# A change to a kernel

A Trainium2 kernel in Tile. Each change is traced through the code before it is run; then its result is given, and at the end why.

## The inputs

From the reference program:

~~~python
D_MODEL = 1024
BATCH = 1
SEQ = 1024
DEPTH = 1
CHUNK = 64
D_MIX = D_MODEL
RET_WIDTH = D_MIX // 2
RET_HEADS = 4
RET_DK = RET_WIDTH // RET_HEADS
RET_DV = RET_WIDTH // RET_HEADS
ROPE_BASE = 10000.0
GLA_WIDTH = D_MIX - RET_WIDTH
GLA_HEADS = 4
GLA_KEY_WIDTH = GLA_WIDTH // 2
GLA_DK = GLA_KEY_WIDTH // GLA_HEADS
GLA_DV = GLA_WIDTH // GLA_HEADS
GLA_GATE_RANK = 16
GLA_GATE_TAU = 16.0
D_FF = 4 * D_MODEL
LN_EPS = 1e-5
DEEPNORM_ALPHA = (2.0 * DEPTH) ** 0.25
DEEPNORM_BETA = (8.0 * DEPTH) ** -0.25
IN_SPLITS = (RET_WIDTH, RET_WIDTH, RET_WIDTH, RET_WIDTH,
             GLA_KEY_WIDTH, GLA_KEY_WIDTH, GLA_WIDTH, GLA_WIDTH, GLA_GATE_RANK)
D_IN_PROJ = sum(IN_SPLITS)
VALUE_SLOTS = (2, 6)
_first_inputs = first_inputs
_narrow_inputs = first_inputs
MEM_LEN = 256
D_MIX_2 = D_MODEL
SSD_WIDTH = D_MIX_2 // 2
SSD_HEAD_DIM = 64
SSD_HEADS = SSD_WIDTH // SSD_HEAD_DIM
SSD_GROUPS = 2
SSD_HEADS_PER_GROUP = SSD_HEADS // SSD_GROUPS
SSD_STATE = 128
SSD_CONV = 4
def setup_inputs(seed=0):
    out = dict(first_inputs(seed))
    for name, value in second_inputs(seed + 1).items():
        if name != "x":
            out[name + "_2"] = value
    return out
def setup_inputs(seed=0):
    import zlib
    import numpy as np
    out = dict(_drawn_inputs(seed))
    spreads = {}
    factors = {}
    for name, (base, spread) in spreads.items():
        noise = np.random.default_rng([zlib.crc32(name.encode()), seed]).standard_normal(out[name].shape)
        drawn = base * np.exp(spread * noise) if base else spread * noise
        out[name] = jnp.asarray(drawn.astype(out[name].dtype))
    for name, factor in factors.items():
        out[name] = (out[name] * factor).astype(out[name].dtype)
    return out
~~~

## The kernel

This version passes the check below. Parts that the changes do not touch are left out, as marked.

~~~python
import numpy as _np
import concourse.bass as bass
import concourse.tile as tile
from concourse import mybir
F32 = mybir.dt.float32
F32R = mybir.dt.float32r
I32 = mybir.dt.int32
ACTF = mybir.ActivationFunctionType
ALU = mybir.AluOpType
PSUM = bass.MemoryType.PSUM
DRAM = bass.MemoryType.DRAM
S = 1024
D = 1024
FF = 4096
NB = 8
# ... lines 16 to 18 left out
RSQRT = (-3.8583171367645264, 6.076014518737793, -5.060410022735596, 2.843571186065674)
class Net:
    def __init__(self, tc, ctx, I, O):
        self.tc, self.nc, self.I, self.O = tc, tc.nc, I, O
# ... lines 23 to 25 left out
        self.pool = e(tc.tile_pool(name="big", bufs=1))
        self.dp = e(tc.tile_pool(name="dram", bufs=1, space=DRAM))
        self.pp = e(tc.tile_pool(name="ps", bufs=1, space=PSUM))
# ... lines 29 to 36 left out
    def const(self, shape, name, src, dt=F32):
        t = self.cp.tile(shape, dt, name=name)
        self.nc.sync.dma_start(out=t, in_=src)
        return t
    BUFS = dict(U=4, X=8, H=8, W=8, S=6, half=6, ev=4, bc=3)
    def page(self, tag, dt=F32, shape=None):
        self.n += 1
        return self.low.get(tag, self.pool).tile(shape or [128, 1024], dt, tag=tag, bufs=self.BUFS[tag], name=f"{tag}{self.n}")
    def small(self, shape, dt=F32, tag="sm", bufs=8):
        self.n += 1
        return self.pool.tile(shape, dt, tag=tag, bufs=bufs, name=f"{tag}{self.n}")
    def ev(self):
        return self.small([128, 512], tag="ev", bufs=self.BUFS["ev"])
    def half(self, shape=None, dt=F32):
        return self.small(shape or [128, 512], dt, tag="half", bufs=self.BUFS["half"])
    def ps(self, tag="mm", shape=None):
        self.n += 1
        return self.pp.tile(shape or [128, 1024 if tag == "sc" else 512], F32, tag=tag, bufs=2, name=f"ps{self.n}")
    def dram(self, shape, name):
        return self.dp.tile(shape, F32, name=name)
    def bcast(self, row):
        t = self.small([128, 1024], tag="bc", bufs=self.BUFS["bc"])
        self.nc.sync.dma_start(out=t, in_=row.partition_broadcast(128))
        return t
    def pvec(self, name):
        o, n = PV[name]
        return self.cv[:, o:o + n]
# ... lines 64 to 74 stand in the diff
            in_=src[r0:r0 + 128 * kt, c0:c0 + C].rearrange("(k p) c -> p k c", p=128))
        if gate is not None:
            self.nc.gpsimd.tensor_tensor(out=sv, in0=sv, in1=gate, op=ALU.mult)
# ... lines 78 to 88 stand in the diff
        n = len(L)
        mm = self.nc.tensor.matmul
        for k in range(n):
            (lh, ll), (rh, rl) = L[k], R[k]
# ... lines 93 to 97 left out
    def act_lhs(self, T, t):
        sl = slice(t % 4 * 128, t % 4 * 128 + 128)
        return [(T[t // 4][0][:, k, sl], T[t // 4][1][:, k, sl]) for k in range(8)]
    def rsqrt(self, v, n):
        nc = self.nc
        c0, c1, c2, c3 = RSQRT
        y = self.small([128, 8])[:, 0:n]
        w = self.small([128, 16], tag="rs", bufs=4)
# ... lines 106 to 108 left out
        if n == 1:
            ts(out=t, in0=y, scalar1=y, scalar2=v, op0=ALU.mult, op1=ALU.mult)
            ts(out=p, in0=t, scalar1=c0, scalar2=t, op0=ALU.add, op1=ALU.mult)
# ... lines 112 to 114 left out
        else:
            nc.vector.tensor_tensor(out=t, in0=y, in1=y, op=ALU.mult)
            nc.vector.tensor_tensor(out=t, in0=t, in1=v, op=ALU.mult)
            stt(out=p, in0=t, scalar=c0, in1=t, op0=ALU.add, op1=ALU.mult)
            stt(out=p, in0=p, scalar=c1, in1=t, op0=ALU.add, op1=ALU.mult)
# ... lines 120 to 130 stand in the diff
        nc.vector.tensor_scalar(out=v, in0=mv[:, 1:2], scalar1=EPS, scalar2=None, op0=ALU.add)
        r = self.rsqrt(v, 1)
        if act:
            nc.vector.tensor_scalar(out=v, in0=mv[:, 0:1], scalar1=-1.0, scalar2=r, op0=ALU.mult, op1=ALU.mult)
# ... lines 135 to 141 stand in the diff
            for j in range(4):
# ... lines 143 to 158 stand in the diff
    def new_T(self):
        return [self.page_pair() for _ in range(2)]
    def page_pair(self):
        return tuple(self.page("U", F32R, [128, 8, 512]) for _ in range(2))
    def modulation(self):
        nc, I = self.nc, self.I
        c = self.pvec("c")
        sc = self.cp.tile([128, 8], F32, name="silu_c")
        th = self.small([128, 8])
        nc.scalar.activation(out=th, in_=c, func=ACTF.Tanh, scale=0.5)
# ... lines 169 to 172 left out
    def mod_first(self, j, name, plus):
        nc = self.nc
        w = [self.page("U", F32, [128, 4, 1024]) for _ in range(2)]
        KD = 6
        acc = w[0][:, 0, :]
        for k in range(8):
            nc.sync.dma_start(out=w[k // 4][:, k % 4, :],
                              in_=self.I["w_ada"][128 * k:128 * k + 128, j * 1024:(j + 1) * 1024])
            if k == 0:
                nc.vector.tensor_scalar(out=acc, in0=acc, scalar1=self.silu_c[:, 0:1], scalar2=None, op0=ALU.mult)
            elif k < KD:
                nc.vector.scalar_tensor_tensor(out=acc, in0=w[k // 4][:, k % 4, :], scalar=self.silu_c[:, k:k + 1], in1=acc,
# ... lines 185 to 187 left out
        ps = self.ps("tr")
        for f in range(8):
            fs = slice(128 * f, 128 * f + 128)
            nc.tensor.matmul(out=ps[:, f:f + 1], lhsT=acc[:, fs], rhs=self.ones[:, 0:1], start=True, stop=False)
# ... lines 192 to 198 left out
    def mod_acc(self, j):
        nc = self.nc
        acc = self.page("bc")
# ... lines 202 to 211 left out
        return acc
    def mod_feat(self, j, name, plus=0.0):
        nc = self.nc
        acc = yield from self.mod_acc(j)
        ps = self.ps("tr")
        for k in range(8):
            nc.tensor.matmul(out=ps[:, k:k + 1], lhsT=acc[:, k * 128:(k + 1) * 128], rhs=self.ones[:, 0:1],
                             start=True, stop=True)
        m = self.cp.tile([128, 8], F32, name=name)
        nc.vector.scalar_tensor_tensor(out=m, in0=ps[:, 0:8], scalar=plus, in1=self.pvec("b_ada")[:, 8 * j:8 * j + 8],
                                       op0=ALU.add, op1=ALU.add)
        self.mod[name] = m
    def mod_row(self, j, name):
        nc = self.nc
        acc = yield from self.mod_acc(j)
        g = self.small([128, 1024], tag="bc", bufs=self.BUFS["bc"])
        nc.sync.dma_start(out=g[0:1, :], in_=self.I["b_ada"][0:1, j * 1024:(j + 1) * 1024])
        for h in range(2):
            ps = self.ps()
            sl = slice(512 * h, 512 * h + 512)
            nc.tensor.matmul(out=ps[0:1, :], lhsT=self.ones[:, 0:1], rhs=acc[:, sl], start=True, stop=True)
            nc.vector.tensor_tensor(out=g[0:1, sl], in0=ps[0:1, :], in1=g[0:1, sl], op=ALU.add)
        d = self.dram([1, 1024], name)
# ... lines 235 to 238 left out
        yield from self.mod_feat(3, "shift2")
        yield from self.mod_row(2, "gate1")
        yield from self.mod_row(5, "gate2")
    def normalize4(self, ys):
# ... lines 243 to 249 stand in the diff
        v = self.small([128, 8])
        nc.vector.tensor_scalar(out=v[:, 0:4], in0=mv[:, :, 1], scalar1=EPS, scalar2=None, op0=ALU.add)
        r = self.rsqrt(v[:, 0:4], 4)
        nc.vector.scalar_tensor_tensor(out=v[:, 4:8], in0=mv[:, :, 0], scalar=-1.0, in1=r, op0=ALU.mult, op1=ALU.mult)
        for t, y in enumerate(ys):
            nc.scalar.activation(out=y, in_=y, func=ACTF.Identity, scale=r[:, t:t + 1], bias=v[:, 4 + t:5 + t])
    def first_norm(self, x):
# ... lines 257 to 268 left out
        T = self.new_T()
        sc, sh = self.mod["scale1"], self.mod["shift1"]
        for h in range(2):
            if h:
                self.normalize4(xs[4:])
            for k in range(8):
# ... lines 275 to 277 left out
                full = self.half()
                hi, lo = T[h][0][:, k, :], T[h][1][:, k, :]
                if k % 4 == 3:
                    nc.scalar.activation(out=full, in_=ps, func=ACTF.Identity, scale=sc[:, k:k + 1], bias=sh[:, k:k + 1])
                    nc.scalar.copy(out=hi, in_=full)
# ... lines 283 to 301 left out
def _rows(ap, t):
    return ap[t * 128:(t + 1) * 128, :]
class Mix1(Net):
    def feat_out(self, T, W, m, h, ps_tag="mm"):
        ps = self.ps(ps_tag)
        self.mm3(ps, [(a[:, m], b[:, m]) for a, b in W], self.act_rhs(T, h))
        return ps
    def tok_out(self, T, W, t, C=512, ps_tag="mm"):
        ps = self.ps(ps_tag)
        self.mm3(ps[:, 0:C], self.act_lhs(T, t), W)
        return ps
    def gla_proj(self, T):
        nc, I = self.nc, self.I
        w_in = I["w_in"]
        W = self.wcols(w_in, 3584, 16)
# ... lines 317 to 327 left out
        for j in range(2):
            la = self.page("H")
            m = self.page("H")
            for h in range(2):
# ... lines 332 to 334 left out
                nc.scalar.activation(out=la[:, sl], in_=ps, func=ACTF.Abs, bias=gb[:, j:j + 1])
                nc.vector.tensor_scalar(out=m[:, sl], in0=ps, scalar1=gb[:, j:j + 1], scalar2=0.0,
                                        op0=ALU.add, op1=ALU.min)
            nc.scalar.activation(out=la, in_=la, func=ACTF.Exp, scale=-1.0)
            nc.scalar.activation(out=la, in_=la, func=ACTF.Ln, bias=1.0)
            nc.vector.tensor_tensor(out=m, in0=m, in1=la, op=ALU.subtract)
# ... lines 341 to 343 left out
        for s in range(2):
            W = self.wcols(w_in, 2048 + 256 * s, 256)
            for j in range(2):
                for h in range(2):
                    o = self.ev()
                    ps = self.feat_out(T, W, slice(128 * j, 128 * j + 128), h)
                    nc.scalar.activation(out=o, in_=ps, func=ACTF.Copy, scale=0.125 if s == 0 else 1.0)
# ... lines 351 to 354 left out
    def tok_proj(self, T, c0, name, gate):
        nc = self.nc
        d = self.dram([S, 512], name)
        W = self.wcols(self.I["w_in"], c0, 512)
        for t in range(NB):
            ps = self.tok_out(T, W, t)
            o = self.ev()
            if gate:
                nc.scalar.activation(out=o, in_=ps, func=ACTF.Tanh, scale=0.5)
                nc.vector.scalar_tensor_tensor(out=o, in0=o, scalar=1.0, in1=ps, op0=ALU.add, op1=ALU.mult)
            else:
                nc.scalar.copy(out=o, in_=ps)
            (nc.sync if gate else nc.scalar).dma_start(out=_rows(d, t), in_=o)
            yield
# ... lines 369 to 375 stand in the diff
            nc.vector.bn_aggr(out=mv[:, h, :], in_=st[:, h, :])
        v = self.small([128, 8])
        if center:
            nc.vector.tensor_scalar(out=v[:, 0:4], in0=mv[:, :, 1], scalar1=EPS, scalar2=None, op0=ALU.add)
# ... lines 380 to 387 left out
        for h in range(4):
            if center:
                nc.scalar.activation(out=y[:, h, :], in_=o[:, h, :], func=ACTF.Identity, scale=r[:, h:h + 1],
                                     bias=v[:, 4 + h:5 + h])
            else:
                nc.scalar.activation(out=y[:, h, :], in_=o[:, h, :], func=ACTF.Copy, scale=r[:, h:h + 1])
# ... lines 394 to 396 left out
        ps = self.ps("tr")
        for h in range(4):
            nc.tensor.transpose(ps[:, h * 128:(h + 1) * 128], y[:, h, :], self.ident)
        nc.vector.tensor_tensor(out=f, in0=ps.rearrange("p (a b) -> p a b", b=128), op=ALU.mult,
                                in1=w.unsqueeze(2).broadcast_to([128, 4, 128]))
    def pipe(self, gens, oldest=False):
        live, gens, d = [], list(gens), 1 if oldest else -1
        while gens or live:
            if gens:
                live.append(gens.pop(0))
            live = [g for g in live[::d] if next(g, self) is not self][::d]
# ... lines 408 to 410 left out
        for _ in main:
# ... lines 412 to 417 left out
    def gla_setup(self):
        nc, I = self.nc, self.I
# ... lines 420 to 426 left out
        st = self.half([128, 2, 2, 128])
# ... lines 428 to 430 left out
    def gla_block(self, i):
# ... lines 432 to 439 left out
        for j in range(2):
            q, k, b = qkb[:, 0, j, :], qkb[:, 1, j, :], qkb[:, 2, j, :]
            E = self.page("X")[:, 0:896].rearrange("p (l c) -> p l c", c=128)
            for l in range(7):
                w = 64 >> l
                bv = b.rearrange("p (g c) -> p g c", c=2 * w)
# ... lines 446 to 485 left out
        ps = self.ps("tr")
# ... lines 487 to 503 left out
    def ret_proj(self, T):
        nc, I = self.nc, self.I
        self.r_gd = yield from self.tok_proj(T, 1536, "rg", True)
        self.r_qk = self.dram([128, 2, 4, S], "r_qk")
        for s in range(2):
            for g in range(2):
                W = self.wcols(I["w_in"], 512 * s + 256 * g, 256)
# ... lines 511 to 518 left out
        nc, I = self.nc, self.I
# ... lines 520 to 546 left out
        ps = self.ps("tr").rearrange("p (h c) -> p h c", c=128)
# ... lines 548 to 551 left out
        ps = self.ps("tr").rearrange("p (h c) -> p h c", c=128)
# ... lines 553 to 569 left out
    def wout_load(self, src, gate=None, ks=(0, 2, 4, 6), out=None):
        nc = self.nc
        out = out or [[None] * 8 for _ in range(2)]
        for n in range(2):
            for k in ks:
                st = self.page("S")
                tag = "W" if k < 4 else "X"
                hi, lo = self.page(tag, F32R), self.page(tag, F32R)
                nc.sync.dma_start(out=st.rearrange("p (k c) -> p k c", c=512),
                                  in_=src[128 * k:128 * k + 256, 512 * n:512 * n + 512].rearrange("(k p) c -> p k c", p=128))
                if gate is not None:
                    sv = st.rearrange("p (k c) -> p k c", c=512)
                    nc.gpsimd.tensor_tensor(out=sv, in0=sv, op=ALU.mult, in1=gate[:, 512 * n:512 * n + 512].unsqueeze(1)
                                            .broadcast_to([128, 2, 512]))
                self.split(st, hi, lo)
                for j in range(2):
                    out[n][k + j] = (hi[:, j * 512:j * 512 + 512], lo[:, j * 512:j * 512 + 512])
        return out
    def out_stage(self, W, srcs, res, finish):
        nc = self.nc
        for i in range(NB):
            st = self.page("S").rearrange("p (k c) -> p k c", c=128)
            k = 0
            for d, n in srcs:
                nc.sync.dma_start(out=st[:, k:k + n, :], in_=d[:, :, 128 * i:128 * i + 128])
                k += n
            if i == 0:
                P = self.page_pair()
            M = [P[z][:, :, 128 * i:128 * i + 128] if i < 4 else
                 self.page("H", F32R).rearrange("p (k c) -> p k c", c=128) for z in range(2)]
            self.split(st, M[0], M[1])
            y = self.page("H")
            nc.sync.dma_start(out=y, in_=_rows(res, i))
            for n in range(2):
                c = slice(512 * n, 512 * n + 512)
# ... lines 605 to 608 left out
            finish(i, y)
    def block1_out(self):
        nc, I = self.nc, self.I
        T = self.new_T()
        lw, lb = self.bcast(I["ln1_w"][0]), self.bcast(I["ln1_b"][0])
        self.x1d = self.dram([S, D], "x1")
# ... lines 615 to 628 stand in the diff
        self.n += 1
        hd = [self.dram([128, 7, 2, 512], f"mlp_h{self.n}_{c}") for c in range(NC)]
        wd = [self.dram([128, 3, 2, 512], f"mlp_w{self.n}_{c}") for c in range(NC)]
        v2 = lambda z: z.rearrange("p (j c) -> p j c", c=512)
        def rows2(c, z, n):
            return w2[512 * c:512 * c + 512, 512 * n:512 * n + 512].rearrange("(j z p) d -> z p j d", j=2, z=2)[z]
        l5 = lambda z: z[:, 0:512]
        r5 = lambda z: z[:, 512:1024]
        def w2_sums(f):
            b1, b2 = self.page("S"), self.page("S")
            nc.sync.dma_start(out=b1, in_=w2[128 * f:128 * f + 128, :])
            nc.sync.dma_start(out=b2, in_=w2[128 * f + 128:128 * f + 256, :])
            tt(out=r5(b2), in0=r5(b2), in1=r5(b1), op=ALU.subtract)
            tt(out=l5(b1), in0=r5(b2), in1=l5(b1), op=ALU.add)
            tt(out=l5(b2), in0=l5(b1), in1=l5(b2), op=ALU.subtract)
            for k, x in enumerate((l5(b1), r5(b2), l5(b2))):
                nc.sync.dma_start(out=wd[f // 4][:, k, f // 2 % 2], in_=x)
        def pair(tag, st):
            hi, lo = self.page(tag, F32R), self.page(tag, F32R)
            self.split(st, hi, lo)
            return v2(hi), v2(lo)
        def raw(f):
            st = self.page("S")
            nc.sync.dma_start(out=st, in_=w1[f])
            return st
        def lhs(pr, o, n):
            return [(pr[0][:, o + 128 * k:o + 128 * k + 128], pr[1][:, o + 128 * k:o + 128 * k + 128]) for k in range(n)]
        def flat_pair(st):
            hi, lo = self.page("W", F32R), self.page("W", F32R)
            self.split(st, hi, lo)
            return hi, lo
# ... lines 660 to 680 left out
        T1, T2, T3, T4 = [None] * 2, [None] * 2, [None] * 2, [None] * 2
# ... lines 682 to 757 left out
        W = [load_std(f) for f in range(4)]
        A = [v2(self.page("X")) for _ in range(4)]
        standard(W, A, [(h, m) for h in range(2) for m in range(4)])
        t_sums(0)
        W = [load_std(f) for f in range(4, 6)]
# ... lines 763 to 767 left out
        standard(W, A, [(h, m) for m in range(2) for h in range(2)])
        ops = []
        nxt = prepare(ST, ops)
        for _ in nxt:
            pass
        for _ in sums(4, A[0], A[1]):
# ... lines 774 to 784 left out
        def load(src):
            st = self.page("S")
            nc.sync.dma_start(out=v2(st), in_=src)
            return st
        def operands(c, prods):
            out = []
            raw = {}
            for i, k in prods:
                Hp = pair("H", load(hd[c][:, i]))
                if k in ("T2", "T3", "T4"):
                    w = load(wd[c][:, int(k[1]) - 2])
                elif k == "T1":
                    w = load(rows2(c, 0, 1))
                    tt(out=w, in0=w, in1=raw["B11"], op=ALU.subtract)
                else:
                    raw[k] = w = load(rows2(c, int(k[1]) - 1, int(k[2]) - 1))
                out.append((Hp, pair("W", w)))
            return out
        def product(banks, c, Hp, Wp, tiles=range(4), first=0, end=NC - 1):
            for t4 in tiles:
# ... lines 805 to 820 stand in the diff
                return [p[t // 2][:, 512 * (t % 2):512 * (t % 2) + 512] for t in range(4)]
            return [self.ps("mm"), self.ps("mm"), self.ps("tr"), self.ps("tr")]
        if gate is not None:
            gate = gate()
        for g, prods in enumerate((((0, "B11"), (3, "T1")), ((4, "T2"), (5, "T3")), ((1, "B21"), (6, "B22")))):
            P = [banks(True), banks(False)]
# ... lines 827 to 832 stand in the diff
                if g == 0:
                    y[t], y[t + 4] = self.page("X"), self.page("X")
                    nc.scalar.copy(out=L(t), in_=P[0][t])
                elif g == 1:
                    tt(out=R(t), in0=P[0][t], in1=L(t), op=ALU.add)
                else:
                    tt(out=L(t), in0=P[0][t], in1=L(t), op=ALU.add)
            for t in range(4):
                if g == 0:
                    nc.scalar.copy(out=R(t + 4), in_=P[1][t])
                elif g == 1:
                    tt(out=L(t + 4), in0=P[1][t], in1=R(t), op=ALU.add)
                    tt(out=R(t), in0=R(t), in1=R(t + 4), op=ALU.add)
                    tt(out=R(t + 4), in0=R(t + 4), in1=L(t + 4), op=ALU.add)
                else:
                    tt(out=R(t), in0=P[1][t], in1=R(t), op=ALU.add)
        P = banks(True)
        tail = []
        for c in range(NC):
            (Hp, Wp), = operands(c, ((2, "T4"),))
            if c < NC - 2:
                product(P, c, Hp, Wp)
                if c % 2:
                    finish(c // 2)
            else:
                tail.append((c, Hp, Wp))
        finish(3)
# ... lines 860 to 898 stand in the diff
        nc, I = self.nc, self.I
        M = [tuple(self.page("X", F32R, [128, 4, 256]) for _ in range(2)) for _ in range(2)]
        for t in range(2):
            mt = self.page("H")
            nc.sync.dma_start(out=mt, in_=_rows(I["mem_2"], t))
            for g in range(2):
# ... lines 905 to 908 left out
                hi, lo = (M[g][z][:, :, t * 128:t * 128 + 128] for z in range(2))
                self.split(ps.rearrange("p (k c) -> p k c", c=128), hi, lo)
        self.mk = [(M[k // 4][0][:, k % 4, :], M[k // 4][1][:, k % 4, :]) for k in range(8)]
    def kv_proj(self):
        nc, I, mk = self.nc, self.I, self.mk
        self.kd = self.dram([D, 256], "kT")
        self.vd = self.dram([256, D], "v")
        for c in range(4):
            W = self.wcols(I["xa_wk_2"], 256 * c, 256)
            for m in range(2):
                ps = self.ps()
                sl = slice(128 * m, 128 * m + 128)
                self.mm3(ps[:, 0:256], [(a[:, sl], b[:, sl]) for a, b in W], mk)
                o = self.ev()
                nc.scalar.copy(out=o[:, 0:256], in_=ps[:, 0:256])
                nc.scalar.dma_start(out=_rows(self.kd, 2 * c + m), in_=o[:, 0:256])
            yield
        for n in range(2):
            W = self.wcols(I["xa_wv_2"], 512 * n, 512)
            for t in range(2):
                ps = self.ps()
                sl = slice(128 * t, 128 * t + 128)
                self.mm3(ps, [(a[:, sl], b[:, sl]) for a, b in mk], W)
                o = self.ev()
# ... lines 933 to 956 left out
    def dt_proj(self, T):
        nc, I = self.nc, self.I
        w = I["w_in_2"]
        W = self.wcols(w, 1536, 8)
# ... lines 961 to 965 left out
        ps = self.ps("tr")
        for t in range(NB):
            nc.tensor.transpose(ps[:, 8 * t:8 * t + 8], dtT[:, 128 * t:128 * t + 128], self.ident[0:8, 0:8])
        row = self.small([128, 3, 8], tag="srow", bufs=1)
        for k, name in enumerate(("ssd_dt_bias_2", "ssd_a_log_2", "ssd_d_2")):
            nc.sync.dma_start(out=row[:, k, :], in_=I[name][0].partition_broadcast(128))
        dt = self.small([128, 64], tag="s_dt", bufs=1)
        self.s_d = row[:, 2, :]
        b8 = lambda k: row[:, k, :].unsqueeze(1).broadcast_to([128, 8, 8])
# ... lines 975 to 978 left out
        adt = self.small([128, 64], tag="s_adt", bufs=1)
# ... lines 980 to 982 left out
        ps = self.ps("tr")
        for k, l in enumerate((self.tri[:, 0], self.tri[:, 1], self.ones)):
            nc.tensor.matmul(out=ps[:, 64 * k:64 * k + 64], lhsT=l, rhs=adt, start=True, stop=True)
        self.s_exp = self.small([128, 3, 64], tag="s_exp", bufs=1)
        nc.scalar.activation(out=self.s_exp.rearrange("p a b -> p (a b)"), in_=ps[:, 0:192], func=ACTF.Exp)
    def z_tile(self, T, t):
# ... lines 989 to 995 stand in the diff
        nc.vector.scalar_tensor_tensor(out=o, in0=o, scalar=1.0, in1=ps, op0=ALU.add, op1=ALU.mult)
        nc.sync.dma_start(out=_rows(self.s_zd, t), in_=o)
    def conv(self, o, raw, w):
        for k in range(1, 4):
            self.nc.vector.scalar_tensor_tensor(out=o[:, k:], in0=raw[:, 0:S - k], scalar=w[:, 3 - k:4 - k],
                                                in1=o[:, k:], op0=ALU.mult, op1=ALU.add)
    def xbc_proj(self, T):
        nc, I = self.nc, self.I
        hw = self.small([128, 40], tag="hw", bufs=1)
        nc.vector.tensor_scalar(out=hw[:, 0:32], in0=self.pvec("ssd_conv_w"), scalar1=0.5, scalar2=None, op0=ALU.mult)
        nc.vector.tensor_scalar(out=hw[:, 32:40], in0=self.pvec("ssd_conv_b"), scalar1=0.5, scalar2=None, op0=ALU.mult)
        self.s_xd = self.dram([128, 8, S], "s_xbc")
        for c in range(4):
            W = self.wcols(I["w_in_2"], 512 + 256 * c, 256)
            for m in range(2):
                j = 2 * c + m
                raw, o = self.page("X"), self.page("X")
                for h in range(2):
                    sl = slice(512 * h, 512 * h + 512)
                    ps = self.feat_out(T, W, slice(128 * m, 128 * m + 128), h)
                    nc.scalar.copy(out=raw[:, sl], in_=ps)
                    nc.scalar.activation(out=o[:, sl], in_=ps, func=ACTF.Identity, scale=hw[:, 4 * j + 3:4 * j + 4],
                                         bias=hw[:, 32 + j:33 + j])
# ... lines 1019 to 1022 left out
    def ssd_setup(self):
        self.s_St = self.half()
        self.nc.vector.memset(self.s_St, 0.0)
        self.s_od = self.dram([128, 4, S], "s_od")
    def ssd_block(self, i):
        nc = self.nc
        sl = slice(128 * i, 128 * i + 128)
# ... lines 1030 to 1037 left out
        ps = self.ps("tr")
# ... lines 1039 to 1041 left out
        ps = self.ps("tr")
# ... lines 1043 to 1094 left out
        ps = self.ps("tr")
# ... lines 1096 to 1108 left out
    def rg_mixer(self, T):
        nc, I = self.nc, self.I
# ... lines 1111 to 1128 left out
        for m in range(2):
            raw, xc = self.page("X"), self.page("X")
            for h in range(2):
# ... lines 1132 to 1134 left out
                nc.scalar.activation(out=xc[:, sl], in_=ps, func=ACTF.Identity, scale=cw[:, 4 * m + 3:4 * m + 4],
                                     bias=cb[:, m:m + 1])
# ... lines 1137 to 1182 left out
        return self.small([128, 8], tag="s5t", bufs=20)[:, 0:n]
# ... lines 1184 to 1213 left out
    def s5_setup(self):
        nc, I = self.nc, self.I
        tt, ts, stt = nc.vector.tensor_tensor, nc.vector.tensor_scalar, nc.vector.scalar_tensor_tensor
# ... lines 1217 to 1221 left out
        step, _ = self.exp_acc(par[:, 16:24])
        a, b, th, s1, s2, co, t, t2 = (self.tiny() for _ in range(8))
        tt(out=a, in0=lre, in1=step, op=ALU.mult)
        tt(out=b, in0=lim, in1=step, op=ALU.mult)
# ... lines 1226 to 1232 left out
        tt(out=s2, in0=s2, in1=s2, op=ALU.mult)
# ... lines 1234 to 1236 left out
        r8, _ = self.exp_acc(t)
# ... lines 1238 to 1241 left out
        tt(out=pre[:, 1, :], in0=ea, in1=co, op=ALU.mult)
        tt(out=pim[:, 1, :], in0=ea, in1=s1, op=ALU.mult)
# ... lines 1244 to 1253 left out
        tt(out=fre, in0=em1, in1=co, op=ALU.mult)
        stt(out=fre, in0=s2, scalar=-2.0, in1=fre, op0=ALU.mult, op1=ALU.add)
        fim = pim[:, 1, :]
        tt(out=den, in0=lre, in1=lre, op=ALU.mult)
        tt(out=t, in0=lim, in1=lim, op=ALU.mult)
        tt(out=den, in0=den, in1=t, op=ALU.add)
# ... lines 1260 to 1263 left out
        tt(out=qre, in0=qre, in1=den, op=ALU.mult)
        tt(out=qim, in0=qim, in1=den, op=ALU.mult)
# ... lines 1266 to 1268 left out
        C = bb[:, 0]
# ... lines 1270 to 1274 left out
        page = lambda: self.small([128, 1024], tag="bc", bufs=self.BUFS["bc"])
# ... lines 1276 to 1331 left out
        for _ in range(9):
# ... lines 1333 to 1346 left out
    def s5_mixer(self, T):
        nc, I = self.nc, self.I
        tt = nc.vector.tensor_tensor
        page = lambda: self.page("X")
        v3 = lambda z: z.rearrange("p (a n) -> p a n", n=128)
        W = self.wcols(I["w_in_2"], 1544, 256)
# ... lines 1353 to 1374 left out
        V = []
# ... lines 1376 to 1389 left out
        tt(out=Are, in0=V[0], in1=co, op=ALU.mult)
        tt(out=t, in0=V[1], in1=sn, op=ALU.mult)
        tt(out=Are, in0=Are, in1=t, op=ALU.add)
        tt(out=Aim, in0=V[1], in1=co, op=ALU.mult)
        tt(out=t, in0=V[0], in1=sn, op=ALU.mult)
        tt(out=Aim, in0=Aim, in1=t, op=ALU.subtract)
        for x in (Are, Aim):
            nc.vector.tensor_tensor_scan(out=x, data0=dec, data1=x, initial=0.0, op0=ALU.mult, op1=ALU.add)
        H = [page(), page()]
# ... lines 1399 to 1404 left out
        M = [self.page("H") for _ in range(2)]
# ... lines 1406 to 1410 left out
        P = [self.page("H") for _ in range(2)]
# ... lines 1412 to 1416 left out
        for m in range(2):
# ... lines 1418 to 1429 left out
            nc.gpsimd.tensor_tensor(out=y, in0=y, op=ALU.mult,
                                    in1=drow[:, 128 * m:128 * m + 128].rearrange("p (g c) -> p g c", g=8)
                                    .unsqueeze(2).broadcast_to([128, 8, 8, 16]))
# ... lines 1433 to 1438 left out
            for h in range(2):
# ... lines 1440 to 1442 left out
                sl = slice(512 * h, 512 * h + 512)
                nc.scalar.activation(out=x[:, sl], in_=ps, func=ACTF.Copy, scale=0.5)
# ... lines 1445 to 1449 left out
        gb = self.small([128, 8], tag="s5t", bufs=20)
        nc.vector.tensor_scalar(out=gb[:, 0:2], in0=self.pvec("s5_glu_b"), scalar1=0.5, scalar2=None, op0=ALU.mult)
        self.s5_od = self.dram([128, 2, S], "s5_od")
        for m in range(2):
            g, o = self.page("H"), self.page("H")
            for h in range(2):
                sl = slice(512 * h, 512 * h + 512)
# ... lines 1457 to 1460 left out
                nc.scalar.activation(out=g[:, sl], in_=ps, func=ACTF.Tanh, scale=0.5, bias=gb[:, m:m + 1])
            nc.vector.scalar_tensor_tensor(out=g, in0=g, scalar=1.0, in1=Y[m], op0=ALU.add, op1=ALU.mult)
            nc.scalar.activation(out=o.rearrange("p (n t) -> p t n", t=8), in_=g.rearrange("p (t n) -> p t n", t=8),
                                 func=ACTF.Copy, scale=0.5)
            nc.sync.dma_start(out=self.s5_od[:, m, :], in_=o)
# ... lines 1466 to 1479 stand in the diff
        nc, I = self.nc, self.I
        v512 = lambda z: z.rearrange("p (m c) -> p m c", c=512)
        if h == 0:
            W = self.wcols(I["xa_wq_2"], 256 * hd, 256)
            st = self.page("S")
            v2 = lambda z: z.rearrange("p (z k c) -> p z k c", z=2, c=256)
            nc.sync.dma_start(out=v2(st)[:, 0], in_=self.kd[256 * hd:256 * hd + 256, :].rearrange("(k p) c -> p k c", p=128))
            nc.sync.dma_start(out=v2(st)[:, 1], in_=self.vd[:, 256 * hd:256 * hd + 256].rearrange("(k p) c -> p k c", p=128))
            kvh, kvl = self.page("bc", F32R), self.page("bc", F32R)
            self.split(st, kvh, kvl)
            K, V = ([(v2(kvh)[:, z, k, :], v2(kvl)[:, z, k, :]) for k in range(2)] for z in range(2))
            st8["w"] = W, K, V
        else:
            W, K, V = st8["w"]
        qh, ql = v512(self.page("H", F32R)), v512(self.page("H", F32R))
        for m in range(2):
            ps = self.feat_out(T, W, slice(128 * m, 128 * m + 128), h)
            nc.scalar.activation(out=qh[:, m, :], in_=ps, func=ACTF.Copy, scale=0.0625)
            nc.vector.scalar_tensor_tensor(out=ql[:, m, :], in0=ps, scalar=0.0625, in1=qh[:, m, :].bitcast(F32),
                                           op0=ALU.mult, op1=ALU.subtract)
        prs = []
        for t2 in range(2):
            ps = self.ps("tr").rearrange("p (t c) -> p t c", c=256)
            for t in range(2):
                ts = slice(128 * (2 * t2 + t), 128 * (2 * t2 + t) + 128)
                self.mm3(ps[:, t], [(qh[:, m, ts], ql[:, m, ts]) for m in range(2)], K)
            pr = self.half([128, 2, 256])
            mx = self.small([128, 8])
            nc.vector.tensor_reduce(out=mx[:, 0:2], in_=ps, axis=mybir.AxisListType.X, op=ALU.max, negate=True)
            for t in range(2):
                nc.scalar.activation(out=pr[:, t], in_=ps[:, t], func=ACTF.Exp, bias=mx[:, t:t + 1],
                                     accum_out=mx[:, 2 + t:3 + t])
            nc.vector.reciprocal(out=mx[:, 4:6], in_=mx[:, 2:4])
            nc.vector.tensor_tensor(out=pr, in0=pr, in1=mx[:, 4:6].unsqueeze(2).broadcast_to([128, 2, 256]),
# ... lines 1514 to 1516 left out
        if h == 0:
            st8["o"] = [self.wpage(I["xa_wo_2"], 256 * hd + 128 * k, 0, 1024) for k in range(2)]
        Wo = st8["o"]
# ... lines 1520 to 1526 left out
        for m in range(2):
            ps = self.ps("tr")
            ms = slice(128 * m, 128 * m + 128)
# ... lines 1530 to 1532 left out
        acc = st8["acc"]
        for t4 in range(4):
            t = 4 * h + t4
            ts = slice(128 * t4, 128 * t4 + 128)
# ... lines 1537 to 1542 stand in the diff
                self.mm3(ps, [(oh[:, m, ts], ol[:, m, ts]) for m in range(2)], [(a[:, 0, c], b[:, 0, c]) for a, b in Wo])
# ... lines 1544 to 1562 stand in the diff
        n = Mix2(tc, ctx, I, out)
        n.modulation()
        n.kv_mem()
        def run(g):
# ... lines 1567 to 1571 left out
        def delay(g, k):
            for _ in range(k):
# ... lines 1574 to 1576 left out
        T, steps = None, [3, 0, 1, 0, 1]
        while T is None:
            n.w_eng = n.nc.gpsimd
            for _ in range(steps.pop(0) if steps else 1):
# ... lines 1581 to 1589 left out
        run(n.weave(n.ret_proj(T), n.pipe(n.gla_block(i) for i in range(NB)), 0.3))
        n.ret_setup()
        n.gate1 = n.bcast(n.mod["gate1"][0])
        n.wout = n.wout_load(I["w_out"], n.gate1, (4, 6))
        run(n.pipe(n.ret_block(i, T) for i in range(NB)))
        T = run(n.block1_out())
        T = n.block1_mlp(T)
# ... lines 1597 to 1603 left out
        T = next(out)
        run(n.weave(n.pipe(n.ssd_block(i) for i in range(NB)), delay(out, 3)))
        T = run(n.attention(T))
# ... lines 1607 to 1612 left out
    I = {k[3:]: nc.dram_tensor(k, v.shape, mybir.dt.from_np(v.dtype), kind="ExternalInput").ap() for k, v in A.items()}
# ... lines 1614 to 1622 left out
def constants():
    f = _np.float32
    i = _np.arange(128)
    K = {"k_ident": _np.eye(128, dtype=f)}
# ... lines 1627 to 1631 left out
        same = (i[:, None] // (2 * w)) == (i[None, :] // (2 * w))
# ... lines 1633 to 1678 left out
~~~

## The check

Each version is built for the chip and then run in the instruction-level simulator with its race detector on. The run must end, and the outputs must be finite and agree with the reference within bounds. A version can fail by a data race, a semaphore race, a deadlock, NaN or inf, wrong values, a read of memory that it has not written, or a refusal by the build. The simulator fills memory that was never written with NaN and refuses most reads of bytes that still belong to an earlier tile. Tile gives a tile its slot at its first write; tiles of one tag take their slots in the order in which the code first writes them, while other ready work may be reordered; a deadlock over slots is found when the kernel is built.

## Change 1, to the kernel above

~~~diff
--- before.py
+++ after.py
@@ -64,11 +64,11 @@
     def split(self, src, hi, lo, lo_eng=None):
         self.nc.scalar.copy(out=hi, in_=src)
         (lo_eng or self.nc.vector).tensor_tensor(out=lo, in0=src, in1=hi.bitcast(F32), op=ALU.subtract)
-    def wpage(self, src, r0, c0, C, kt=None, gate=None):
+    def wpage(self, src, r0, c0, C, kt=None, gate=None, tag="W"):
         kt = kt or 1024 // C
         st = self.page("S")
-        hi = self.page("W", F32R)
-        lo = self.page("W", F32R)
+        hi = self.page(tag, F32R)
+        lo = self.page(tag, F32R)
         sv = st[:, 0:kt * C]
         self.nc.sync.dma_start(
             out=sv.rearrange("p (k c) -> p k c", c=C),
@@ -78,11 +78,11 @@
         self.split(sv, hi[:, 0:kt * C], lo[:, 0:kt * C], self.w_eng)
         return (hi[:, 0:kt * C].rearrange("p (k c) -> p k c", c=C),
                 lo[:, 0:kt * C].rearrange("p (k c) -> p k c", c=C))
-    def wcols(self, src, c0, C, K=1024):
+    def wcols(self, src, c0, C, K=1024, tags="W"):
         per = min(1024 // C, K // 128)
         out = []
         for k in range(0, K // 128, per):
-            h, l = self.wpage(src, 128 * k, c0, C, per)
+            h, l = self.wpage(src, 128 * k, c0, C, per, tag=tags[k * len(tags) // (K // 128)])
             out += [(h[:, j, :], l[:, j, :]) for j in range(per)]
         return out
     def mm3(self, ps, L, R, start=True, stop=True):
@@ -120,11 +120,16 @@
             stt(out=p, in0=p, scalar=c2, in1=t, op0=ALU.add, op1=ALU.mult)
             stt(out=y, in0=p, scalar=c3, in1=y, op0=ALU.add, op1=ALU.mult)
         return y
-    def normalize(self, y, out, act=False):
-        nc = self.nc
-        st = self.small([128, 2, 6], tag="st", bufs=4)
-        for h in range(2):
-            nc.vector.bn_stats(out=st[:, h, :], in_=y[:, h * 512:(h + 1) * 512])
+    def half_stats(self, y, h, st=None):
+        if st is None:
+            st = self.small([128, 2, 6], tag="st", bufs=6)
+        self.nc.vector.bn_stats(out=st[:, h, :], in_=y[:, h * 512:(h + 1) * 512])
+        return st
+    def normalize(self, y, out, act=False, st=None):
+        nc = self.nc
+        if st is None:
+            st = self.half_stats(y, 1)
+        self.half_stats(y, 0, st)
         mv = self.small([128, 8])
         nc.vector.bn_aggr(out=mv[:, 0:2], in_=st.rearrange("p a b -> p (a b)"))
         v = self.small([128, 8])[:, 0:1]
@@ -135,7 +140,7 @@
             nc.scalar.activation(out=out, in_=y, func=ACTF.Identity, scale=r, bias=v)
         else:
             nc.vector.tensor_scalar(out=out, in0=y, scalar1=mv[:, 0:1], scalar2=r, op0=ALU.subtract, op1=ALU.mult)
-    def to_T(self, y, t, T, scale, bias, acts=(0,)):
+    def to_T(self, y, t, T, scale, bias):
         nc = self.nc
         for g in range(2):
             ps = self.ps("tr")
@@ -143,16 +148,10 @@
                 k = 4 * g + j
                 nc.tensor.transpose(ps[:, j * 128:(j + 1) * 128], y[:, k * 128:(k + 1) * 128], self.ident)
             full = self.half()
-            if g in acts:
-                for j in range(4):
-                    k = 4 * g + j
-                    nc.scalar.activation(out=full[:, j * 128:(j + 1) * 128], in_=ps[:, j * 128:(j + 1) * 128],
-                                         func=ACTF.Identity, scale=scale[:, k:k + 1], bias=bias[:, k:k + 1])
-            else:
-                v = lambda z: z.rearrange("p (k c) -> p k c", c=128)
-                b = lambda z: z[:, 4:8].unsqueeze(2).broadcast_to([128, 4, 128])
-                nc.vector.tensor_tensor(out=v(full), in0=v(ps), in1=b(scale), op=ALU.mult)
-                nc.gpsimd.tensor_tensor(out=v(full), in0=v(full), in1=b(bias), op=ALU.add)
+            for j in range(4):
+                k = 4 * g + j
+                nc.scalar.activation(out=full[:, j * 128:(j + 1) * 128], in_=ps[:, j * 128:(j + 1) * 128],
+                                     func=ACTF.Identity, scale=scale[:, k:k + 1], bias=bias[:, k:k + 1])
             sl = slice(t % 4 * 128, t % 4 * 128 + 128)
             hi, lo = T[t // 4][0][:, 4 * g:4 * g + 4, sl], T[t // 4][1][:, 4 * g:4 * g + 4, sl]
             self.split(full.rearrange("p (k c) -> p k c", c=128), hi, lo)
@@ -243,7 +242,7 @@
         nc = self.nc
         mv = self.small([128, 4, 2])
         for t, y in enumerate(ys):
-            st = self.small([128, 2, 6], tag="st", bufs=4)
+            st = self.small([128, 2, 6], tag="st", bufs=6)
             for h in range(2):
                 nc.vector.bn_stats(out=st[:, h, :], in_=y[:, h * 512:(h + 1) * 512])
             nc.vector.bn_aggr(out=mv[:, t, :], in_=st.rearrange("p a b -> p (a b)"))
@@ -369,7 +368,7 @@
         return d
     def head_norm(self, o, sg, w, center, y, f):
         nc = self.nc
-        st = self.small([128, 4, 6], tag="st", bufs=4)
+        st = self.small([128, 4, 6], tag="st", bufs=6)
         mv = self.small([128, 4, 2])
         for h in range(4):
             nc.vector.bn_stats(out=st[:, h, :], in_=o[:, h, :])
@@ -615,14 +614,14 @@
         def finish(i, y):
             self.normalize(y, y, True)
             nc.vector.tensor_tensor(out=y, in0=y, in1=lw, op=ALU.mult)
-            nc.gpsimd.tensor_tensor(out=y, in0=y, in1=lb, op=ALU.add)
+            nc.vector.tensor_tensor(out=y, in0=y, in1=lb, op=ALU.add)
             nc.sync.dma_start(out=_rows(self.x1d, i), in_=y)
             self.normalize(y, y, True)
             self.to_T(y, i, T, self.mod["scale2"], self.mod["shift2"])
         W = self.wout_load(I["w_out"], self.gate1, (0, 2), self.wout)
         yield from self.out_stage(W, [(self.r_od, 4), (self.g_od, 4)], I["x"], finish)
         return T
-    def mlp(self, T, w1, w2, res, last, gate=None, then=None):
+    def mlp(self, T, w1, w2, res, last, gate=None, then=None, end=None, aff=None):
         nc = self.nc
         tt = nc.vector.tensor_tensor
         NC = FF // 512
@@ -805,16 +804,26 @@
                 ts = slice(128 * t4, 128 * t4 + 128)
                 self.mm3(banks[t4], [(Hp[0][:, j, ts], Hp[1][:, j, ts]) for j in range(2)],
                          [(Wp[0][:, j], Wp[1][:, j]) for j in range(2)], start=c == first, stop=c == end)
-        y = [None] * NB
+        y, st = [None] * NB, [None] * NB
         L = lambda t: y[t][:, 0:512]
         R = lambda t: y[t][:, 512:1024]
-        def finish(t):
+        def add_rest(t):
             r = self.page("S")
-            nc.sync.dma_start(out=r, in_=_rows(res, t))
+            nc.sync.dma_start(out=r, in_=_rows(rest, t))
             if gate is not None:
                 tt(out=y[t], in0=y[t], in1=gate, op=ALU.mult)
             nc.vector.scalar_tensor_tensor(out=y[t], in0=r, scalar=ALPHA, in1=y[t], op0=ALU.mult, op1=ALU.add)
-            last(t, y[t])
+        def finish(t):
+            add_rest(t)
+            last(t, y[t], None)
+        rest = res
+        if aff is not None:
+            rest = self.dram([S, D], f"rest{self.n}")
+        def affine_rest(t):
+            r = self.page("S")
+            nc.sync.dma_start(out=r, in_=_rows(res, t))
+            aff(r)
+            nc.sync.dma_start(out=_rows(rest, t), in_=r)
         def banks(wide):
             if wide:
                 p = [self.ps("sc") for _ in range(2)]
@@ -827,6 +836,12 @@
             for c in range(NC):
                 if g == 0:
                     w2_sums(4 * c)
+                if g == 1 and aff is not None:
+                    affine_rest(c)
+                if g == 2 and c % 2:
+                    t = 4 + c // 2
+                    add_rest(t)
+                    st[t] = self.half_stats(y[t], 1)
                 for z, (Hp, Wp) in enumerate(operands(c, prods)):
                     product(P[z], c, Hp, Wp)
             for t in range(4):
@@ -860,39 +875,46 @@
         for t in range(4):
             for c, Hp, Wp in tail:
                 product(P, c, Hp, Wp, tiles=(t,))
-            tt(out=L(t + 4), in0=L(t + 4), in1=P[t], op=ALU.subtract)
+            p = P[t]
+            if gate is not None:
+                p = self.ev()
+                tt(out=p, in0=P[t], in1=gate[:, 0:512], op=ALU.mult)
+            tt(out=L(t + 4), in0=L(t + 4), in1=p, op=ALU.subtract)
             if then is not None:
                 then(t)
-            finish(t + 4)
+            last(t + 4, y[t + 4], st[t + 4])
         for t in range(4, NB):
             if then is not None:
                 then(t)
+            if end is not None:
+                end(t - 4, y[t - 4])
+                end(t, y[t])
     def add_res(self, acc, ps, first):
         if first:
             self.nc.vector.scalar_tensor_tensor(out=acc, in0=acc, scalar=ALPHA, in1=ps, op0=ALU.mult, op1=ALU.add)
         else:
             self.nc.vector.tensor_tensor(out=acc, in0=ps, in1=acc, op=ALU.add)
-    def norm_end(self, w, b, wv, bv, T, d):
-        nc = self.nc
+    def affine(self, w, b):
         rows = []
-        def last(t, acc):
+        def apply(y):
             if not rows:
                 rows.extend((self.bcast(w), self.bcast(b)))
-            lw, lb = rows
-            self.normalize(acc, acc, True)
-            if T is not None:
-                self.to_T(acc, t, T, wv, bv)
-            (nc.vector if T is None else nc.gpsimd).tensor_tensor(out=acc, in0=acc, in1=lw, op=ALU.mult)
-            nc.gpsimd.tensor_tensor(out=acc, in0=acc, in1=lb, op=ALU.add)
-            nc.sync.dma_start(out=_rows(d, t), in_=acc)
-        return last
+            self.nc.vector.tensor_tensor(out=y, in0=y, in1=rows[0], op=ALU.mult)
+            self.nc.vector.tensor_tensor(out=y, in0=y, in1=rows[1], op=ALU.add)
+        return apply
     def block1_mlp(self, T):
         I = self.I
         self.x2d = self.dram([S, D], "x2")
         T2 = self.new_T()
-        last = self.norm_end(I["ln2_w"][0], I["ln2_b"][0], self.pvec("ln2_w"), self.pvec("ln2_b"), T2, self.x2d)
+        aff = self.affine(I["ln2_w"][0], I["ln2_b"][0])
+        def last(t, y, st):
+            self.normalize(y, y, True, st)
+            self.to_T(y, t, T2, self.pvec("ln2_w"), self.pvec("ln2_b"))
+        def end(t, y):
+            aff(y)
+            self.nc.sync.dma_start(out=_rows(self.x2d, t), in_=y)
         self.mlp(T, I["w_ff1"], I["w_ff2"], self.x1d, last, lambda: self.bcast(self.mod["gate2"][0]),
-                 lambda t: self.z_tile(T2, t))
+                 lambda t: self.z_tile(T2, t), end)
         return T2
 class Mix2(Mix1):
     def kv_mem(self):
@@ -989,7 +1011,7 @@
         nc = self.nc
         if t == 0:
             self.s_zd = self.dram([S, 512], "s_z")
-            self.s_zw = self.wcols(self.I["w_in_2"], 0, 512)
+            self.s_zw = self.wcols(self.I["w_in_2"], 0, 512, tags="WH")
         ps = self.tok_out(T, self.s_zw, t)
         o = self.ev()
         nc.scalar.activation(out=o, in_=ps, func=ACTF.Tanh, scale=0.5)
@@ -1466,14 +1488,11 @@
     def block2_out(self):
         nc, I = self.nc, self.I
         T = self.new_T()
-        lw, lb = self.bcast(I["ln1_g_2"][0]), self.bcast(I["ln1_b_2"][0])
         self.h1d = self.dram([S, D], "h1")
         def finish(i, y):
-            self.normalize(y, y)
+            self.normalize(y, y, True)
+            nc.sync.dma_start(out=_rows(self.h1d, i), in_=y)
             self.to_T(y, i, T, self.pvec("ln1_g_2"), self.pvec("ln1_b_2"))
-            nc.vector.tensor_tensor(out=y, in0=y, in1=lw, op=ALU.mult)
-            nc.gpsimd.tensor_tensor(out=y, in0=y, in1=lb, op=ALU.add)
-            nc.sync.dma_start(out=_rows(self.h1d, i), in_=y)
         yield T
         yield from self.out_stage(self.wout, [(self.s_od, 4), (self.s5_od, 2), (self.rg_od, 2)], self.x2d, finish)
     def attn_part(self, T, hd, h, st8):
@@ -1537,6 +1556,10 @@
             if hd == 0:
                 acc[t] = self.page("X")
                 nc.sync.dma_start(out=acc[t], in_=_rows(self.h1d, t))
+                for n in range(2):
+                    c = slice(512 * n, 512 * n + 512)
+                    nc.vector.tensor_tensor(out=acc[t][:, c], in0=acc[t][:, c], in1=st8["g"][n], op=ALU.mult)
+                    nc.vector.tensor_tensor(out=acc[t][:, c], in0=acc[t][:, c], in1=st8["b"][n], op=ALU.add)
             for n in range(2):
                 c = slice(512 * n, 512 * n + 512)
                 ps = self.ps("sc")[:, 0:512]
@@ -1544,19 +1567,28 @@
                 self.add_res(acc[t][:, c], ps, hd == 0)
             if hd == 3:
                 if t == 0:
-                    st8["T"] = T2 = self.new_T()
-                    st8["last"] = self.norm_end(I["ln2_g_2"][0], I["ln2_b_2"][0], self.pvec("ln2_g_2"),
-                                                self.pvec("ln2_b_2"), T2, self.h2d)
-                st8["last"](t, acc[t])
+                    st8["T"] = self.new_T()
+                self.normalize(acc[t], acc[t], True)
+                nc.sync.dma_start(out=_rows(self.h2d, t), in_=acc[t])
+                self.to_T(acc[t], t, st8["T"], self.pvec("ln2_g_2"), self.pvec("ln2_b_2"))
     def attention(self, T):
         self.h2d = self.dram([S, D], "h2")
         st8 = {"acc": [None] * NB}
+        for k, name in (("g", "ln1_g_2"), ("b", "ln1_b_2")):
+            st8[k] = [self.ev() for _ in range(2)]
+            for n in range(2):
+                self.nc.sync.dma_start(out=st8[k][n],
+                                       in_=self.I[name][0, 512 * n:512 * n + 512].partition_broadcast(128))
         yield from self.pipe((self.attn_part(T, j // 2, j % 2, st8) for j in range(8)), oldest=True)
         return st8["T"]
     def block2_mlp(self, T):
         I = self.I
-        last = self.norm_end(I["ln3_g_2"][0], I["ln3_b_2"][0], None, None, None, self.O)
-        self.mlp(T, I["mlp_w1_2"], I["mlp_w2_2"], self.h2d, last)
+        ln3 = self.affine(I["ln3_g_2"][0], I["ln3_b_2"][0])
+        def last(t, y, st):
+            self.normalize(y, y, t < 4, st)
+            ln3(y)
+            self.nc.sync.dma_start(out=_rows(self.O, t), in_=y)
+        self.mlp(T, I["mlp_w1_2"], I["mlp_w2_2"], self.h2d, last, aff=self.affine(I["ln2_g_2"][0], I["ln2_b_2"][0]))
 def build(tc, I, out):
     from contextlib import ExitStack
     with ExitStack() as ctx:
~~~

### Trace

1. The hunks in order.
- `wpage`/`wcols`: a tag parameter, default `"W"`.
- `half_stats`, `normalize`: bn_stats split by half, order 1 then 0; tag `st` bufs 4 to 6.
- `to_T`: `acts` and the DVE/GpSimd branch go; all eight affines run on ScalarE.
- `normalize4`, `head_norm`: `st` bufs 6.
- `block1_out`: the bias add moves from gpsimd to vector.
- `mlp`: `end`, `aff`, `add_rest`, `affine_rest`, DRAM `rest`; residual and gate for rows 4 to 7 move into g == 2; the tail uses an `ev` tile.
- `norm_end` becomes `affine`; `block1_mlp` defers its affine to `end`.
- `z_tile`: `tags="WH"`.
- `block2_out`: h1d holds the unscaled norm. `attn_part`/`attention`: four `ev` tiles hold ln1 g and b, applied on load; h2d holds the unscaled norm.
- `block2_mlp`: ln2 affine rebuilt through `aff`, ln3 in `last`.

2. Tag indexing. For z, C=512 gives `per = min(2, 8) = 2`, so k = 0, 2, 4, 6 and `k * 2 // 8` = 0, 0, 1, 1: four W pages and four H pages. With the default, `len(tags)` is 1; K=1024 gives `k // 8` = 0 for k up to 7. In bounds.

3. Can z's pages deadlock with the tail? `tail` holds c = 6 and 7, each two H and two W, so 4 H and 4 W. z's first call, `then(0)`, follows both `operands` calls in the code. 4 + 4 = 8 against `W=8` and `H=8`. Pages of c ≤ 5 are freed by products written earlier. z's pages live to `then(7)`, and the printed remainder of `mlp` takes no W or H page. Closed.

4. Statistics. With `st=None`, `half_stats(y, 1)` makes the tile and `half_stats(y, 0, st)` fills slot 0, so both 6-element groups are written before `bn_aggr`. Each reads its own columns; aggregation over equal halves does not depend on write order. In place, `out=y` comes after both.

5. Is R(t+4) final when its statistics are taken in g == 2? The updates are: g0 copies P[1] into R(t+4); g1 sets L(t+4), adds R(t+4) into R(t), then `tt(out=R(t + 4), in0=R(t + 4), in1=L(t + 4), ...)`. In g2 only L(t) and R(t), t < 4, are touched. The tail alters only `L(t + 4)`. So R(t+4) is complete after g1. At c = 1, 3, 5, 7, t = 4, 5, 6, 7; each row gets `add_rest` exactly once, then `half_stats(y[t], 1)`.

6. Algebra of L. Old: gate·(L − P) + ALPHA·r. New: gate·L + ALPHA·r, then minus `gate[:, 0:512]`·P. L is columns 0:512, so the gate slice matches. With no gate, `p = P[t]` is subtracted directly. The product takes one PSUM input and one SBUF input, and the following subtraction takes two SBUF inputs from partition 0, so no second PSUM operand and no quadrant mismatch arises. Equal up to rounding.

7. Rows 0 to 3: `finish` runs at c = 1, 3, 5 for t = 0, 1, 2, then `finish(3)`. `L(t)` and `R(t)` are complete after g2, and `last(t, y[t], None)` makes its own statistics. The tail calls `last(t + 4, ...)` with no second `add_rest`. No row misses its residual or gets it twice.

8. Slots of `st`: st[4] to st[7] are held from g2 to the tail, plus one for each of finish 0 to 3. Five live against 6. With the old 4 this would have blocked. The two extra slots are 24 fp32 elements each at most, together about 0.2 KiB per partition; no total can be formed from the printed lines.

9. Slots of `bc`, 3. Block 1: the gate, live to the tail, plus ln2 w and b from the first `end` call: three. Block 2: `aff` takes two at g == 1, last used by `affine_rest(7)`; ln3's two are first written at `finish(0)`, after g == 2. A third slot is free and the fourth need is met by the released ln2 rows. The ln2 rows depend on nothing later, so no cycle. `attention` no longer takes rows beside kvh/kvl.

10. `rest`. In block 2 `affine_rest(c)` for c = 0 to 7 writes all eight row tiles of the [S, D] DRAM tile; the first read is `add_rest(4)` in g == 2. Written before read, under a Tile-tracked DRAM tile. `rest` is bound before any call of the closure. S pages: the temporary is freed by its own store, whose completion needs nothing held by a later S page; the `raw["B11"]` page is used in g == 0 for T1, not across g == 1. In block 1 `aff` is None, so `rest = res` is x1d.

11. Deferred affine in block 1. `last` normalizes y and `to_T` reads it; `end` then does `aff(y)` and stores x2d. The calls `end(t - 4)` and `end(t)` for t = 4 to 7 cover 0 to 7. Transposes read y before the in-place multiply, an ordering Tile records from the tile accesses. X holds eight y pages, `X=8`, and z_tile takes no X. T2 columns for `then(t)`, t < 4, come from finish(t); for 4 to 7 from the tail, before the last loop. `p = self.ev()` and z's `o` are both short-lived against 4 slots.

12. Does holding four `ev` tiles through attention deadlock? `ev=4`, so g0, g1, b0, b1 take every slot until t = 7 of hd 0. Their DMAs come after the previous phase has been written out, so earlier ev tiles are freed without them. The printed lines of `attn_part` use `half`, `H`, `S`, `bc`, `X` and `W`, never `ev`. Lines 1514 to 1516, 1520 to 1526 and 1530 to 1532 are left out; an ev tile there in hd 0 would have to wait for one of these four slots, but nothing printed shows one.

13. Attention values. `I[name][0, 512 * n:512 * n + 512].partition_broadcast(128)` is a 1-D row of 512 into [128, 512]. At hd 0 the page gets norm·g + b in each half before `add_res` with `first` true multiplies by ALPHA. h1 is restored. h2d stores the norm; `to_T` applies ln2 g and b from `pvec`, names the old code used too; the residual regains them through `affine_rest`. The multiply and add use two SBUF inputs starting at partition 0.

14. Does `block2_out` store before modification? y is normalized, stored, and read by `to_T`; nothing printed writes it afterwards. In `block2_mlp`, `t < 4` selects ScalarE and otherwise the tensor_scalar (y − mean)·r, the same value. The output DMA follows `ln3(y)`.

15. Engine moves. gpsimd adds become vector adds on SBUF operands; the ScalarE affine in `to_T` reads PSUM, which the Trainium skill's PSUM page allows, with per-partition scale and bias columns k = 0 to 7 inside the 8-wide vectors. No printed caller passes `acts`.

16. Weighing. No fault was found in the printed lines. The riskiest access is the set of four resident `ev` tiles, closed for the printed lines by the absence of `self.ev()` in `attn_part`; next is the early gate and residual on rows 4 to 7, closed by `tt(out=R(t + 4), ...)` in g1 being its last update. The forecast is a pass, with an ev deadlock in left-out lines as the residual risk.

Verdict before the run: it passes the check (chance of passing: 85 in 100).

### Result

The version passed the check. It also gave the right result on a Trainium2 chip.

## Why change 1 passed

A near version deadlocked:

~~~text
DeadlockException: Deadlock detected!
Tile W1839_10953 (needed by I-10956, InstTensorCopy from kernel.py::65) is waiting for a slot of tag 'W' of pool 'lowW' (bufs=8); all of that tag's slots are held by W1813_10863, W1814_10864, W1819_10875, W1820_10876, W1833_10941, W1834_10942, W1836_10947, W1837_10948.
Tile S1978_11931 (needed by I-11934, InstDMACopy from kernel.py::73) is waiting for a slot of tag 'S' of pool 'big' (bufs=6); all of that tag's slots are held by S1838_10952, S1841_10958, S1897_11425, S1911_11533, S1914_11539, S1975_11925.
[cut]
~~~

From that version to this one:

~~~diff
--- before.py
+++ after.py
@@ -65,9 +65,9 @@
         self.nc.scalar.copy(out=hi, in_=src)
         (lo_eng or self.nc.vector).tensor_tensor(out=lo, in0=src, in1=hi.bitcast(F32), op=ALU.subtract)
-    def wpage(self, src, r0, c0, C, kt=None, gate=None):
+    def wpage(self, src, r0, c0, C, kt=None, gate=None, tag="W"):
         kt = kt or 1024 // C
         st = self.page("S")
-        hi = self.page("W", F32R)
-        lo = self.page("W", F32R)
+        hi = self.page(tag, F32R)
+        lo = self.page(tag, F32R)
         sv = st[:, 0:kt * C]
         self.nc.sync.dma_start(
@@ -79,9 +79,9 @@
         return (hi[:, 0:kt * C].rearrange("p (k c) -> p k c", c=C),
                 lo[:, 0:kt * C].rearrange("p (k c) -> p k c", c=C))
-    def wcols(self, src, c0, C, K=1024):
+    def wcols(self, src, c0, C, K=1024, tags="W"):
         per = min(1024 // C, K // 128)
         out = []
         for k in range(0, K // 128, per):
-            h, l = self.wpage(src, 128 * k, c0, C, per)
+            h, l = self.wpage(src, 128 * k, c0, C, per, tag=tags[k * len(tags) // (K // 128)])
             out += [(h[:, j, :], l[:, j, :]) for j in range(per)]
         return out
@@ -1012,5 +1012,5 @@
         if t == 0:
             self.s_zd = self.dram([S, 512], "s_z")
-            self.s_zw = self.wcols(self.I["w_in_2"], 0, 512)
+            self.s_zw = self.wcols(self.I["w_in_2"], 0, 512, tags="WH")
         ps = self.tok_out(T, self.s_zw, t)
         o = self.ev()
~~~

The place most likely to break was z's weight load inside the MLP tail. `then(0)` runs in the first tail trip, while the operands of the last two chunks (c = 6 and 7) are still wanted by later `product(P, c, Hp, Wp, tiles=(t,))` calls. Those chunks hold 2 × 2 = 4 W and 4 H pages. z needs four `wpage` calls, that is 8 pages, kept until `then(7)`.

In the near version all 8 carried tag W, so 4 + 8 = 12 against `W=8`. Its message fits. W1813, W1814, W1819 and W1820 are, likely, the tail's two pairs, six names apart as `operands` would number them. W1833, W1834, W1836 and W1837 are likely z's first two calls, and W1839, after S1838, is its third. The blocked instruction is a copy, as in `self.nc.scalar.copy(out=hi, in_=src)`. The S line is likely a consequence, since S1838 and S1841 fit z's third and fourth calls.

Here `tags="WH"` with `tags[k * len(tags) // (K // 128)]` gives W, W, H, H: 4 + 4 W and 4 + 4 H, exactly 8 of each.

The rule, that tiles of one tag share `bufs` slots and a deadlock over them is found while building, comes from the stated check and the message. What kept the tail's own products from running and freeing pages is not named in the message.

The trace in hindsight. Step 3 decided it: "4 + 4 = 8 against `W=8` and `H=8`" recounts correctly, and the near version's W line shows what happens at 12. Step 2 supplied the tag indices behind that count. Step 16 ranked the risk elsewhere, naming the four `ev` tiles first, while the demonstrated danger was the W tag.

Step 12 rested on left-out lines of `attn_part`; the pass settles that no `ev` deadlock occurs there. Step 8's remark that four `st` slots would have blocked is not run. The chip result bears out the values argued in steps 5, 6, 7 and 13.

To carry over. When a prefetch of long-lived weight pages is started inside another phase's tail, count per tag the pages that phase still needs plus the prefetch's own, and compare the sum with `bufs`.
